# A change to a kernel

A Trainium2 kernel in Tile. Each change is traced through the code before it is run; then its result is given, and at the end why.

## The inputs

From the reference program:

~~~python
D_MODEL = 1024
BATCH = 1
SEQ = 512
DEPTH = 2
POOL_WINDOWS = (2, 4, 8, 16)
POOL_GROUP = 64
POOL_WIDTH = POOL_GROUP * len(POOL_WINDOWS)
ATTN_HEADS = 4
ATTN_HEAD_DIM = 64
ATTN_WIDTH = ATTN_HEADS * ATTN_HEAD_DIM
IDX_HEADS = 8
IDX_DIM = 64
TOPK_MAX = 256
Q_BLOCK = 128
HGRN_HEADS = 4
HGRN_EXPAND = 128
HGRN_HEAD_V = 128
HGRN_KW = HGRN_HEADS * HGRN_EXPAND
HGRN_VW = HGRN_HEADS * HGRN_HEAD_V
HGRN_CHUNK = 64
KEY_MAX = 1.0 - 1e-6
REL_BUCKETS = 32
REL_MAX_DIST = 128
D_FF = 2816
N_SUB = 3
DN_ALPHA = (2 * DEPTH) ** 0.25
DN_BETA = (8 * DEPTH) ** -0.25
LN_EPS = 1e-5
RMS_EPS = 1e-6
MIX_WIDTH = POOL_WIDTH + ATTN_WIDTH + HGRN_VW
MIX_IN_WIDTHS = (POOL_WIDTH, ATTN_WIDTH, ATTN_WIDTH, ATTN_WIDTH, IDX_HEADS * IDX_DIM, IDX_DIM, IDX_HEADS,
                 HGRN_KW, HGRN_KW, HGRN_VW, HGRN_VW, 3 * D_MODEL)
MIX_IN_WIDTH = sum(MIX_IN_WIDTHS)
MIX_SPLITS = tuple(int(s) for s in np.cumsum(MIX_IN_WIDTHS)[:-1])
kernel_name = 'hybrid_pool_dsa_hgrn2_block'
def setup_inputs(seed: int = 0) -> dict:
    key = jax.random.key(seed)
    ks = jax.random.split(key, 16)
    f32 = jnp.float32
    def n(k, shape):
        return jax.random.normal(k, shape, f32)
    x = n(ks[0], (BATCH, SEQ, D_MODEL))
    c = n(ks[1], (BATCH, D_MODEL))
    w_ada = n(ks[2], (DEPTH, D_MODEL, N_SUB * 3 * D_MODEL)) * (0.3 * D_MODEL ** -0.5)
    b_ada = 0.01 * n(ks[3], (DEPTH, N_SUB * 3 * D_MODEL))
    ln_g = 1.0 + 0.02 * n(ks[4], (DEPTH, N_SUB, D_MODEL))
    ln_b = 0.02 * n(ks[5], (DEPTH, N_SUB, D_MODEL))
    ffn_w_in = n(ks[6], (DEPTH, 2, D_MODEL, 2 * D_FF)) * D_MODEL ** -0.5
    ffn_w_out = n(ks[7], (DEPTH, 2, D_FF, D_MODEL)) * (DN_BETA * D_FF ** -0.5)
    mix_w_in = n(ks[8], (DEPTH, D_MODEL, MIX_IN_WIDTH)) * D_MODEL ** -0.5
    pool_w = n(ks[9], (DEPTH, len(POOL_WINDOWS), POOL_GROUP, POOL_GROUP)) * POOL_GROUP ** -0.5
    pool_scale = 1.0 + 0.02 * n(ks[10], (DEPTH, POOL_WIDTH))
    rel_bias = 0.5 * n(ks[11], (REL_BUCKETS, ATTN_HEADS))
    hgrn_lb = 1.0 + 0.1 * n(ks[12], (DEPTH, HGRN_KW))
    hgrn_norm_g = 1.0 + 0.02 * n(ks[13], (DEPTH, HGRN_VW))
    row_scale = jnp.concatenate([jnp.full((POOL_WIDTH,), POOL_WIDTH ** -0.5, f32),
                                 jnp.full((ATTN_WIDTH,), ATTN_WIDTH ** -0.5, f32),
                                 jnp.full((HGRN_VW,), HGRN_VW ** -0.5, f32)])
    w_branch = n(ks[14], (DEPTH, MIX_WIDTH, D_MODEL)) * row_scale[None, :, None]
    w_out = n(ks[15], (DEPTH, D_MODEL, D_MODEL)) * (DN_BETA * D_MODEL ** -0.5)
    return {'x': x, 'c': c, 'w_ada': w_ada, 'b_ada': b_ada, 'ln_g': ln_g, 'ln_b': ln_b,
            'ffn_w_in': ffn_w_in, 'ffn_w_out': ffn_w_out, 'mix_w_in': mix_w_in,
            'pool_w': pool_w, 'pool_scale': pool_scale, 'rel_bias': rel_bias,
            'hgrn_lb': hgrn_lb, 'hgrn_norm_g': hgrn_norm_g, 'w_branch': w_branch, 'w_out': w_out}
def setup_inputs(seed=0):
    import zlib
    import numpy as np
    out = dict(_drawn_inputs(seed))
    spreads = {}
    factors = {'b_ada': 5.652,
     'pool_scale': 8.0,
     'hgrn_lb': 8.0,
     'hgrn_norm_g': 28.593,
     'rel_bias': 3.987}
    for name, (base, spread) in spreads.items():
        noise = np.random.default_rng([zlib.crc32(name.encode()), seed]).standard_normal(out[name].shape)
        drawn = base * np.exp(spread * noise) if base else spread * noise
        out[name] = __import__('jax').numpy.asarray(drawn.astype(out[name].dtype))
    for name, factor in factors.items():
        out[name] = (out[name] * factor).astype(out[name].dtype)
    return out
~~~

## The kernel

This version passes the check below. Parts that the changes do not touch are left out, as marked.

~~~python
import math
from contextlib import ExitStack
import numpy as np
import concourse.bass as bass
import concourse.tile as tile
from concourse import mybir
from concourse._compat import with_exitstack
F32 = mybir.dt.float32
F32R = mybir.dt.float32r
U8 = mybir.dt.uint8
AF = mybir.ActivationFunctionType
ALU = mybir.AluOpType
AX = mybir.AxisListType
P = 128
D = 1024
T = 512
DEPTH = 2
DFF = 2816
KT = D // P
NTOK = T // P
NFF = DFF // P
NH = 4
IH = 8
SLOTS = 75
ALPHA = (2 * DEPTH) ** 0.25
LN_EPS = 1e-5
RMS_EPS = 1e-6
KEY_MAX = 1.0 - 1e-6
IDX_SCALE = (64 ** -0.5) * (8 ** -0.5)
TOPK = 128
HALVES = (slice(0, 64), slice(64, 128))
ADA_EVERY = 17000.0
NEG = -1e30
FAR = -3.0e38
MARK = -3.4e38
BW = 640
C_A, C_Q, C_V, C_QI, C_KI, C_HQ, C_HF, C_HI, C_HG, C_G = 0, 256, 768, 1024, 1536, 1608, 2120, 2632, 3144, 3656
K_ID, K_SUM, K_CM, K_RS, K_RC, K_IW, K_OH = 0, 128, 256, 768, 1280, 1312, 1314
K_MK = K_OH + BW
K_END = K_MK + P + 2 * 256
def shape_constants():
# ... lines 42 to 46 left out
    k[:, K_RS:K_RS + T] = (np.arange(T) % 8 != 0)[None, :]
    for g, w in enumerate((2, 4, 8, 16)):
        r = slice(64 * (g % 2), 64 * (g % 2) + 64)
        k[r, K_RC + 16 * (g // 2):K_RC + 16 * (g // 2) + 16] = 1.0 / np.minimum(np.arange(1, 17), w)
# ... lines 51 to 59 left out
    for n, w in enumerate((8, 16)):
        right = p[(p // w) % 2 == 1]
        lv = (p[:, None] // (2 * w) == right[None, :] // (2 * w)) & ((p[:, None] // w) % 2 == 0)
        m[:, P + 256 * n:P + 256 * (n + 1)] = np.tile(lv, (1, 4))
    return k
class Task:
    def __init__(self, gen, t):
        self.gen, self.t, self.want, self.done = gen, t, None, False
class Pace:
    SLACK = {"V": 2500.0, "S": 2500.0, "G": 4000.0}
    MARGIN = 700.0
    def __init__(self, tc):
        self.tc = tc
        self.clk = {"PE": 0.0, "V": 0.0, "S": 0.0, "G": 0.0}
        self.tasks, self.cur, self.free, self.ticks = [], None, 4, 0
    def cost(self, e, op, n, f32):
        if e == "PE":
            return 147.0 if op == "transpose" else (4.0 * n if f32 else max(n, 256)) / 2.4
        if e == "V":
            return 65.0 + n / (1.92 if op in ("tensor_scalar", "tensor_copy") else 0.96)
        if e == "S":
            return 190.0 + n / 1.4
        return 90.0 + n * (1.0 if op == "tensor_scalar" else 2.2)
    def op(self, e, name, aps, f32, ins):
        n = max(math.prod(a.shape[1:]) for a in aps)
        t0 = self.cur.t if self.cur else self.clk["PE"]
        end = max(self.clk[e], t0) + self.cost(e, name, n, f32)
        self.clk[e] = end
        if self.cur:
            self.cur.t = end + 100.0
            if e == "PE":
                self.tc.keep_in_program_order(ins)
    def spawn(self, gen, delay=0.0):
        task = Task(gen, self.clk["PE"] + delay)
        self.tasks.append(task)
        return task
    def ready(self, task):
        if task.want == "PE":
            return self.clk["PE"] >= task.t + self.MARGIN
        if task.want == "bank":
            return self.free > 0
        if task.want is None:
            return True
        if task.want == "tick":
            return self.ticks > task.seen
        if callable(task.want):
            return task.want()
        return self.clk[task.want] <= self.clk["PE"] + self.SLACK[task.want]
    def step(self, task):
        self.cur = task
        try:
            task.want, task.seen = next(task.gen), self.ticks
        except StopIteration:
            task.done = True
            self.tasks.remove(task)
        self.cur = None
    def tick(self):
        if self.cur is None:
            self.ticks += 1
            for task in list(self.tasks):
                while not task.done and self.ready(task):
                    self.step(task)
    def join(self, *tasks):
        while not all(t.done for t in tasks):
            self.tick()
            if not all(t.done for t in tasks):
                self.clk["PE"] += 200.0
class Paced:
    def __init__(self, pace, eng, name):
        self.pace, self.eng, self.name = pace, eng, name
    def __getattr__(self, op):
        f = getattr(self.eng, op)
        def call(*a, **k):
            ins = f(*a, **k)
            if op != "dma_start":
                out = [k["out"] if "out" in k else a[0]]
                if self.name != "PE":
                    out += [v for v in (*a, *k.values()) if hasattr(v, "shape")]
                self.pace.op(self.name, op, out, self.name == "PE" and a[1].dtype == F32, ins)
            return ins
        return call
@with_exitstack
def kernel_body(
# ... lines 143 to 146 left out
    w_ada: bass.AP,
    b_ada: bass.AP,
    ln_g: bass.AP,
    ln_b: bass.AP,
# ... lines 151 to 155 left out
    rel_bias: bass.AP,
    hgrn_lb: bass.AP,
    hgrn_norm_g: bass.AP,
    w_branch: bass.AP,
# ... lines 160 to 162 left out
):
    nc = tc.nc
    pace = Pace(tc)
    V, S, G, PE = (Paced(pace, e, n) for e, n in ((nc.vector, "V"), (nc.scalar, "S"), (nc.gpsimd, "G"), (nc.tensor, "PE")))
    cp = ctx.enter_context(tc.tile_pool(name="cp", bufs=1))
    wp = ctx.enter_context(tc.tile_pool(name="wp", bufs=SLOTS))
    rp = ctx.enter_context(tc.tile_pool(name="rp", bufs=2))
    hp = ctx.enter_context(tc.tile_pool(name="hp", bufs=3))
    sp = ctx.enter_context(tc.tile_pool(name="sp", bufs=8))
    mp = ctx.enter_context(tc.tile_pool(name="mp", bufs=2))
    pm = ctx.enter_context(tc.tile_pool(name="pm", bufs=4, space=bass.MemoryType.PSUM))
    pq = ctx.enter_context(tc.tile_pool(name="pq", bufs=4, space=bass.MemoryType.PSUM))
    dp = ctx.enter_context(tc.tile_pool(name="dp", bufs=1, space=bass.MemoryType.DRAM))
    def slot(name, dt=F32):
        return wp.tile([P, T], dt, name=name, tag="w")
    def bank(name):
        return pm.tile([P, 512], F32, name=name, tag="mm")
    def sbank(name):
        return pq.tile([P, 512], F32, name=name, tag="sm")
    def claim(name):
        while pace.free == 0:
            yield "bank"
        pace.free -= 1
        return sbank(name)
    def drop():
        pace.free += 1
    def small(w, name):
        return sp.tile([P, w], F32, name=name, tag="s%d" % w)
    kc = cp.tile([P, K_OH], F32, name="kc")
    nc.sync.dma_start(kc[:, 0:K_CM], consts[:, 0:K_CM])
    ident = kc[:, K_ID:K_ID + P]
    cm = kc[:, K_CM:K_CM + T]
    rs_mask = kc[:, K_RS:K_RS + T]
    mk = cp.tile([P, P + 512], U8, name="mk")
    mhalf = cp.tile([P, 4], F32, name="mhalf")
    V.memset(mhalf, -0.5)
    ones = cp.tile([P, 1], F32, name="ones")
    V.memset(ones, 1.0)
    def load_masks():
        nc.sync.dma_start(kc[:, K_CM:K_OH], consts[:, K_CM:K_OH])
        for o in (0, 320):
            mf = slot("mf")
            nc.sync.dma_start(mf[:, 0:320], consts[:, K_MK + o:K_MK + o + 320])
            G.tensor_copy(mk[:, o:o + 320], mf[:, 0:320])
    def rows_T(srcs, n, dst):
        r = slot("rows")
        o = 0
        for ap, m in srcs:
            nc.sync.dma_start(r[o:o + m, 0:P], ap)
            o += m
        def turn():
            ps = sbank("ps_rows")
            PE.transpose(ps[:, 0:n], r[0:n, 0:P], ident[0:n, 0:n])
            tc.keep_in_program_order(V.tensor_copy(dst, ps[:, 0:n]))
        return turn
    condT = cp.tile([P, 8], F32, name="condT")
    rows_T([(c.rearrange("o (r p) -> (o r) p", p=P), 8)], 8, condT)()
    S.activation(condT, condT, AF.Silu)
    badaT = cp.tile([P, 144], F32, name="badaT")
    parT = cp.tile([P, 20], F32, name="parT")
    psT, ngT, lbT = parT[:, 0:4], parT[:, 4:12], parT[:, 12:20]
    def early_params():
        turns = [rows_T([(b_ada[l:l + 1].rearrange("l (r p) -> (l r) p", p=P), 72)], 72, badaT[:, 72 * l:72 * l + 72])
                 for l in range(DEPTH)]
        turns.append(rows_T([(pool_scale.rearrange("l (r p) -> (l r) p", p=P), 4),
                (hgrn_norm_g.rearrange("l (r p) -> (l r) p", p=P), 8),
                (hgrn_lb.rearrange("l (r p) -> (l r) p", p=P), 8)], 20, parT))
        return turns
    modT = {}
    def load_raw(src, k, w, name):
        r = rp.tile([P, k, w], F32, name=name, tag="raw")
        nc.sync.dma_start(r, src.rearrange("(k p) c -> p k c", p=P))
        return r
    def ada_chunk(l, j, q, red):
        acc = slot("ada_acc")
        c0 = j * 3072 + q * 512
        raw = []
        def load():
            k = len(raw)
            if k < KT:
                raw.append(slot("ada_raw"))
                tc.keep_in_program_order(nc.sync.dma_start(raw[k], w_ada[l, k * P:k * P + P, c0:c0 + 512]))
        for k in range(3):
            load()
        t = pace.clk["PE"] + 3000.0
        yield lambda: pace.clk["PE"] >= t
        for k in range(KT):
            load()
            yield "V"
            if k == 0:
                V.tensor_scalar(acc, raw[k], condT[:, 0:1], None, op0=ALU.mult)
            else:
                V.scalar_tensor_tensor(acc, raw[k], condT[:, k:k + 1], acc, op0=ALU.mult, op1=ALU.add)
        tr = slot("ada_tr")
# ... lines 257 to 259 left out
    def ada_sum(l, j, q0, n, red):
        if (l, j) not in modT:
            modT[l, j] = mp.tile([P, 24], F32, name="modT", tag="modT", bufs=4)
# ... lines 263 to 268 left out
        for g in range(4):
            r = slice(32 * g, 32 * g + 32)
            V.tensor_tensor(modT[l, j][r, q0 * 4:(q0 + n) * 4], sums[r, g], badaT[r, o:o + 4 * n], op=ALU.add)
        drop()
    def gate_bc(l, j):
        g = small(8, "gt")
        V.tensor_scalar(g, modT[l, j][:, 16:24], 0.5, 0.5, op0=ALU.mult, op1=ALU.add)
        yield "PE"
        ps = yield from claim("ps_gt")
        PE.transpose(ps[0:8, 0:P], g, ident)
        row = mp.tile([8, P], F32, name="grow", tag="grow")
        S.activation(row, ps[0:8, 0:P], AF.Copy)
        drop()
        d = dp.tile([1, D], F32, name="gd_%d_%d" % (l, j))
        G.dma_start(d.rearrange("o (r p) -> (o r) p", p=P), row)
        gate_d[l, j] = d
    gate_d, ada_t, ada_at = {}, {}, [0.0]
    def ada(l, j, qs):
        red = mp.tile([P, 64], F32, name="red", tag="red")
        q0 = qs[0]
        for q in qs:
            yield lambda: pace.clk["PE"] >= ada_at[0]
            ada_at[0] = pace.clk["PE"] + ADA_EVERY
            yield from ada_chunk(l, j, q, red[:, (q - q0) * 16:(q - q0) * 16 + 16])
            if q in (3, 5):
                yield from ada_sum(l, j, q0, q + 1 - q0, red)
                q0 = 4
        yield from gate_bc(l, j)
    def bcast(row, name):
        res = []
        for h in range(2):
            b = slot(name)
            nc.sync.dma_start(b, row[:, h * 512:h * 512 + 512].broadcast_to([P, 512]))
            res.append(b)
        return res
    def split(src, shape):
        hi = hp.tile(shape, F32R, name="whi", tag="hi")
        lo = hp.tile(shape, F32R, name="wlo", tag="lo")
        S.activation(hi, src, AF.Copy)
        V.tensor_tensor(lo, src, hi.bitcast(F32), op=ALU.subtract)
        return hi, lo
    def split_slot(src, name):
        hi, lo = slot(name + "h", F32R), slot(name + "l", F32R)
        S.activation(hi, src, AF.Copy)
        V.tensor_tensor(lo, src, hi.bitcast(F32), op=ALU.subtract)
        return hi, lo
    def split_rows(src):
        return tuple(zip(*(split_slot(src[:, i], "wk") for i in range(2))))
    def row(w, i, cs):
        return w[i][:, cs] if isinstance(w, tuple) else w[:, i, cs]
    def mm3(ps, st, mv, first, last):
        (sh, sl), (mh, ml) = st, mv
        PE.matmul(ps, sh, mh, start=first, stop=False)
        PE.matmul(ps, sh, ml, start=False, stop=False)
        PE.matmul(ps, sl, mh, start=False, stop=last)
        pace.tick()
    def proj_T(wt, xs, ps, k0=0, nk=KT, tok=slice(0, T)):
        for k in range(k0, k0 + nk):
            mm3(ps, (wt[0][:, k], wt[1][:, k]), (xs[k][0][:, tok], xs[k][1][:, tok]), k == k0, k == k0 + nk - 1)
    def once(f):
        got = []
        def get():
            if not got:
                got.append(f())
            return got[0]
        return get
    def col_units(Wd, c0, n, fns, w=256, raw=None):
        for o in range(0, n, w):
            r = (lambda: raw) if raw is not None else once(lambda o=o: load_raw(Wd[:, c0 + o:c0 + o + min(w, n - o)], KT, min(w, n - o), "raw"))
            for u in range(0, min(w, n - o), P):
                cw = min(P, n - o - u)
                yield (lambda r=r, u=u, cw=cw: split(r()[:, :, u:u + cw], [P, KT, cw])), fns[(o + u) // P]
    def row_units(pairs, nk, Wd, n, w, consume, tail=4):
        for dh in range(n):
            ps, held = [], []
            for k0 in range(0, nk, 4):
                kn = min(4, nk - k0)
                r = once(lambda k0=k0, kn=kn, dh=dh: load_raw(Wd[k0 * P:(k0 + kn) * P, dh * w:dh * w + w], kn, w, "raw_d"))
                for o in range(0, kn, 2):
                    def mm(wt, kb=k0 + o, dh=dh, ps=ps, held=held):
                        if not ps:
                            ps += [bank("ps_d") for _ in range(NTOK)]
                        held.append((kb, wt))
                        if nk - tail <= kb < nk - 2:
                            return
                        for t in range(NTOK):
                            tt = slice(t * P, t * P + P)
                            for kb_, (hi, lo) in held:
                                for i in range(2):
                                    ah, al = pairs[kb_ + i]
                                    mm3(ps[t][:, 0:w], (ah[:, tt], al[:, tt]), (row(hi, i, slice(0, w)), row(lo, i, slice(0, w))), kb_ + i == 0, kb_ + i == nk - 1)
                            if kb == nk - 2:
                                consume(dh, t, ps[t])
                        held.clear()
                    kept = n > 1 and dh == n - 1 and k0 + o >= nk - tail
                    yield (lambda r=r, o=o, kept=kept: split_rows(r()[:, o:o + 2]) if kept else split(r()[:, o:o + 2], [P, 2, w])), mm
    xt = [[None, None] for _ in range(NTOK)]
    def load_x(q):
        for t in range(NTOK):
            if q % 2 == 0:
                xt[t][q // 2] = slot("x")
            c0 = q % 2 * 256
            tc.keep_in_program_order(nc.sync.dma_start(xt[t][q // 2][:, c0:c0 + 256], x[0, t * P:t * P + P, q * 256:q * 256 + 256]))
    modT[0, 0] = mp.tile([P, 24], F32, name="modT", tag="modT", bufs=4)
    gb0 = cp.tile([P, 8], F32, name="gb0")
    raw0 = {}
    def pairs0(a):
        return a.rearrange("p (n c) -> p n c", n=2)
    def load_first(q):
        for k in range(KT):
            raw0[q, k] = slot("ada0")
            tc.keep_in_program_order(nc.sync.dma_start(pairs0(raw0[q, k]),
                                                       pairs0(w_ada[0, k * P:k * P + P, 0:2 * D])[:, :, 256 * q:256 * q + 256]))
    def ada_first(q):
        pin = tc.keep_in_program_order
        acc = slot("ada_acc")
        def chain():
            for k in range(KT):
                pin(V.tensor_scalar(acc, raw0[q, k], condT[:, k:k + 1], None, op0=ALU.mult) if k == 0 else
                    V.scalar_tensor_tensor(acc, raw0[q, k], condT[:, k:k + 1], acc, op0=ALU.mult, op1=ALU.add))
        def finish():
            ps, mod = sbank("ps_ada"), modT[0, 0]
            for r in range(4):
                pin(PE.matmul(ps[:, r:r + 1], acc[:, r * P:r * P + P], ones, start=True, stop=True))
            pin(V.tensor_tensor(pairs0(mod[:, 0:16])[:, :, 2 * q:2 * q + 2], pairs0(ps[:, 0:4]),
                                pairs0(badaT[:, 0:16])[:, :, 2 * q:2 * q + 2], op=ALU.add))
            pin(V.tensor_scalar(gb0[:, 2 * q:2 * q + 2], mod[:, 8 + 2 * q:10 + 2 * q], 1.0, None, op0=ALU.add))
        return chain, finish
    load_first(0)
    param_turns = early_params()
    lnT = cp.tile([P, 96], F32, name="lnT")
    omlb = cp.tile([P, 8], F32, name="omlb")
    def late_params():
        load_masks()
        rows_T([(ln_g.rearrange("l j (r p) -> (l j r) p", p=P), 48), (ln_b.rearrange("l j (r p) -> (l j r) p", p=P), 48)], 96, lnT)()
        pin = tc.keep_in_program_order
        mx, e, sm = small(4, "lbm"), small(8, "lbe"), small(4, "lbs")
        pin(V.tensor_tensor(mx, lbT[:, 0:4], lbT[:, 4:8], op=ALU.max))
        for l in range(DEPTH):
            pin(V.tensor_tensor(e[:, 4 * l:4 * l + 4], lbT[:, 4 * l:4 * l + 4], mx, op=ALU.subtract))
        pin(S.activation(e, e, AF.Exp))
        pin(V.tensor_tensor(sm, e[:, 0:4], e[:, 4:8], op=ALU.add))
        pin(V.reciprocal(sm, sm))
        for l in range(DEPTH):
            pin(V.tensor_tensor(e[:, 4 * l:4 * l + 4], e[:, 4 * l:4 * l + 4], sm, op=ALU.mult))
        pin(V.tensor_tensor(sm, e[:, 0:4], e[:, 4:8], op=ALU.add))
        pin(V.tensor_tensor(omlb[:, 4:8], sm, e[:, 0:4], op=ALU.subtract))
        pin(V.tensor_tensor(omlb[:, 0:4], e[:, 0:4], e[:, 0:4], op=ALU.subtract))
        pin(V.tensor_scalar(omlb, omlb, -1.0, 1.0, op0=ALU.mult, op1=ALU.add))
    bias_r = dp.tile([NH, BW], F32, name="bias_r")
    bias_d = dp.tile([NH, P * BW], F32, name="bias_d")
    def make_bias():
        oh = [slot("oh"), slot("oh2")]
        nc.sync.dma_start(oh[0][0:32, :], consts[0:32, K_OH:K_OH + 512])
        nc.sync.dma_start(oh[1][0:32, 0:P], consts[0:32, K_OH + 512:K_OH + 640])
        rb = mp.tile([32, NH], F32, name="rb", tag="rb", bufs=1)
        nc.sync.dma_start(rb, rel_bias)
        pace.cur.t += 5000.0
        for n, (o, w) in enumerate(((0, 512), (512, 128))):
            yield "PE"
            ps = yield from claim("ps_rb")
            PE.matmul(ps[0:NH, 0:w], rb, oh[n][0:32, 0:w], start=True, stop=True)
            sb = slot("rbo")
            S.activation(sb[0:NH, 0:w], ps[0:NH, 0:w], AF.Copy)
            drop()
            nc.sync.dma_start(bias_r[:, o:o + w], sb[0:NH, 0:w])
        for h in range(NH):
            nc.sync.dma_start(bias_d[h].rearrange("(p f) -> p f", f=BW), bias_r[h:h + 1, :].broadcast_to([P, BW]))
    def prep_scales(l, j):
        gb = small(16, "gb")
        mod = modT[l, j]
        o = (l * 3 + j - 1) * 8
        V.scalar_tensor_tensor(gb[:, 0:8], mod[:, 8:16], 1.0, lnT[:, o:o + 8], op0=ALU.add, op1=ALU.mult)
        V.scalar_tensor_tensor(gb[:, 8:16], mod[:, 8:16], 1.0, lnT[:, 48 + o:56 + o], op0=ALU.add, op1=ALU.mult)
        V.tensor_tensor(gb[:, 8:16], gb[:, 8:16], mod[:, 0:8], op=ALU.add)
        return gb
    def prep_half(gb, xs, half, ks=range(KT)):
        for k2 in ks[::2]:
# ... lines 447 to 449 left out
            for k in (k2, k2 + 1):
                for t in range(2):
                    PE.transpose(ps[:, (k - k2) * 256 + t * P:(k - k2) * 256 + t * P + P],
                                 xt[2 * half + t][k // 4][:, (k % 4) * P:(k % 4) * P + P], ident)
            for k in (k2, k2 + 1):
                hm = mp.tile([P, 256], F32, name="hm", tag="hm", bufs=4)
                pv = ps[:, (k - k2) * 256:(k - k2) * 256 + 256]
                if k % 2:
                    S.activation(hm, pv, AF.Identity, scale=gb[:, k:k + 1], bias=gb[:, 8 + k:9 + k])
                else:
                    V.tensor_scalar(hm, pv, gb[:, k:k + 1], gb[:, 8 + k:9 + k], op0=ALU.mult, op1=ALU.add)
                hh, ll = (a[:, half * 256:half * 256 + 256] for a in xs[k])
                S.activation(hh, hm, AF.Copy)
                V.tensor_tensor(ll, hm, hh.bitcast(F32), op=ALU.subtract)
            drop()
            pace.cur.t = t0
    nxt = {}
    def begin_next(l, j, half):
        l, j = (l, j + 1) if j < 2 else (l + 1, 0)
        if l == DEPTH:
            return
        if half == 0:
            if (l, j) in ada_t:
                pace.join(ada_t[l, j])
            xs = [(slot("xh", F32R), slot("xl", F32R)) for _ in range(KT)]
            nxt[l, j] = [xs, prep_scales(l, j)]
        xs, gb = nxt[l, j][0:2]
        nxt[l, j].append(pace.spawn(prep_half(gb, xs, half), max(0.0, max(pace.clk["V"], pace.clk["G"]) - pace.clk["PE"])))
    def entry(l, j, xs, units, evict):
        ws, pss = [], []
        def first(wt, i):
            if i == 0:
                xs.extend(nxt[l, j][0])
                pace.join(nxt[l, j][2])
            ws.append(wt)
            pss.append(bank("ps_e"))
            m = wt[0].shape[2]
            proj_T(wt, xs, pss[i][0:m, 0:256], tok=slice(0, 256))
            if i == len(units) - 1:
                pace.join(nxt[l, j][3])
                for n, w in enumerate(ws):
                    m = w[0].shape[2]
                    proj_T(w, xs, pss[n][0:m, 256:512], tok=slice(256, 512))
                    evict(n, pss[n])
        for i, (sp_, _) in enumerate(units):
            yield sp_, (lambda wt, i=i: first(wt, i))
    def entry0(xs, Wd, raws, evict):
        pin = tc.keep_in_program_order
        rawx = [[slot("rawx").rearrange("p (k c) -> p k c", k=4) for _ in range(2)] for _ in range(2)]
        def load_w(q):
            rows = slice(256 * q, 256 * q + 256)
            for o, r in zip((0, DFF), raws):
                pin(nc.sync.dma_start(r[:, 2 * q:2 * q + 2], Wd[rows, o:o + 256].rearrange("(k p) c -> p k c", p=P)))
            for o, r in zip((256, DFF + 256), rawx):
                pin(nc.sync.dma_start(r[q // 2][:, q % 2 * 2:q % 2 * 2 + 2], Wd[rows, o:o + P].rearrange("(k p) c -> p k c", p=P)))
        load_x(0)
        load_w(0)
        for q in range(1, 4):
            load_first(q)
            load_x(q)
            load_w(q)
        pss = [bank("ps_e") for _ in range(4)] + [sbank("ps_e") for _ in range(2)]
        xs.extend((slot("xh", F32R), slot("xl", F32R)) for _ in range(KT))
        ws = []
        for n in range(3):
            ws.append([(a[:, 0:4], a[:, 4:8]) for a in (hp.tile([P, KT, P], F32R, name="w" + t, tag=t) for t in ("hi", "lo"))])
        for n in range(3):
            ws.append([[slot("we", F32R).rearrange("p (k c) -> p k c", k=4) for _ in range(2)] for _ in range(2)])
        steps = [ada_first(q) for q in range(4)]
        pxs = {}
        def transposed(k):
            pxs[k] = sbank("ps_x")
            for t in range(NTOK):
                pin(PE.transpose(pxs[k][:, t * P:t * P + P], xt[t][k // 4][:, (k % 4) * P:(k % 4) * P + P], ident))
        def modulated(q):
            for k in (2 * q, 2 * q + 1):
                a = slot("hm")
                pin(S.activation(a, pxs[k], AF.Identity, scale=gb0[:, k:k + 1], bias=modT[0, 0][:, k:k + 1]))
                pin(S.activation(xs[k][0], a, AF.Copy))
                pin(V.tensor_tensor(xs[k][1], a, xs[k][0].bitcast(F32), op=ALU.subtract))
        def weights(q):
            kr = slice(q % 2 * 2, q % 2 * 2 + 2)
            for n, (hi, lo) in enumerate(ws):
                src = raws[n % 2][:, 2 * q:2 * q + 2, n // 2 * P:n // 2 * P + P] if n < 4 else rawx[n % 2][q // 2][:, kr]
                pin(S.activation(hi[q // 2][:, kr], src, AF.Copy))
                pin(V.tensor_tensor(lo[q // 2][:, kr], src, hi[q // 2][:, kr].bitcast(F32), op=ALU.subtract))
        def products(k, ns):
            for n in ns:
                hi, lo = (a[k // 4][:, k % 4] for a in ws[n])
                for i, (a, b) in enumerate(((hi, xs[k][0]), (lo, xs[k][0]), (hi, xs[k][1]))):
                    pin(PE.matmul(pss[n], a, b, start=k == 0 and i == 0, stop=k == KT - 1 and i == 2))
        steps[0][0]()
        for turn in param_turns:
            turn()
        steps[0][1]()
        transposed(0)
        transposed(1)
        for q in range(4):
            modulated(q)
            weights(q)
            if q < 3:
                steps[q + 1][0]()
            products(2 * q, range(6))
            products(2 * q + 1, range(3))
            if q < 3:
                steps[q + 1][1]()
                transposed(2 * q + 2)
                transposed(2 * q + 3)
            products(2 * q + 1, range(3, 6))
        for n in range(6):
            evict(n, pss[n])
        late_params()
    def affine(l, j):
        l, j = (l, j - 1) if j else (l - 1, 2)
        if l < 0:
            return
        gr = bcast(ln_g[l, j:j + 1], "lng")
        br = bcast(ln_b[l, j:j + 1], "lnb")
        yield
        for h in range(2):
            for t in range(NTOK):
                for r, op in ((gr, ALU.mult), (br, ALU.add)):
                    tc.keep_in_program_order(V.tensor_tensor(xt[t][h], xt[t][h], r[h], op=op))
                yield
    def beside(units, gen):
        def go(mm):
            def f(wt):
                mm(wt)
                next(gen, None)
            return f
        for sp_, mm in units:
            yield sp_, go(mm)
    def finish(t, mv, rstd, gr, br):
        nb = small(1, "nb")
        V.scalar_tensor_tensor(nb, mv[:, 0:1], -1.0, rstd, op0=ALU.mult, op1=ALU.mult)
        a, b = xt[t]
        S.activation(b, b, AF.Identity, scale=rstd, bias=nb)
        e = V if t == NTOK - 1 else G
        e.tensor_tensor(b, b, gr[1], op=ALU.mult)
        V.scalar_tensor_tensor(a, a, mv[:, 0:1], gr[0], op0=ALU.subtract, op1=ALU.mult)
        V.scalar_tensor_tensor(a, a, rstd, br[0], op0=ALU.mult, op1=ALU.add)
        e.tensor_tensor(b, b, br[1], op=ALU.add)
        for h in range(2):
            nc.sync.dma_start(out[0, t * P:t * P + P, h * 512:h * 512 + 512], xt[t][h])
    def residual_norm(l, j):
        stats, gate, fin = {}, [], []
        final = l == DEPTH - 1 and j == 2
        def consume(dh, t, ps):
            if not gate:
                gate.extend(bcast(gate_d.pop((l, j)), "gate"))
            if t not in stats:
                stats[t] = mp.tile([P, 2, 6], F32, name="stats", tag="stats", bufs=4)
                if final and not fin:
                    fin.extend((bcast(ln_g[l, j:j + 1], "lng"), bcast(ln_b[l, j:j + 1], "lnb")))
            tmp = slot("tmp")
            V.tensor_tensor(tmp, ps, gate[dh], op=ALU.mult)
            V.scalar_tensor_tensor(xt[t][dh], xt[t][dh], ALPHA, tmp, op0=ALU.mult, op1=ALU.add)
            V.bn_stats(out=stats[t][:, dh, :], in_=xt[t][dh])
            if dh == 1:
                mv = small(2, "mv")
# ... lines 610 to 616 left out
                for h in range(2):
                    V.tensor_scalar(xt[t][h], xt[t][h], mv[:, 0:1], rstd, op0=ALU.subtract, op1=ALU.mult)
                if t % 2:
                    begin_next(l, j, t // 2)
        return consume
    def ffn(l, f, background):
        j = 2 * f
        xs, hT, gate_ps = [], [], {}
        W1, W2 = ffn_w_in[l, f], ffn_w_out[l, f]
        def evict(n, ps):
            if n == 0:
                background()
            if n % 2 == 0:
                gate_ps[n // 2] = ps
                return
            s = slot("s")
            S.activation(s, gate_ps.pop(n // 2), AF.Silu)
            V.tensor_tensor(s, s, ps, op=ALU.mult)
            hT.append(split_slot(s, "h"))
        def run(n):
            def mm(wt):
                ps = bank("ps_f")
                proj_T(wt, xs, ps)
                evict(n, ps)
            return mm
        units = []
        raws = (None, None) if l + j else [rp.tile([P, KT, 256], F32, name="raw", tag="raw") for _ in range(2)]
        for i in (range(0, NFF, 2) if l + j else range(3, NFF, 2)):
            m = min(2, NFF - i)
            g, u = (list(col_units(W1, o + i * P, m * P, [run(2 * (i + a) + b) for a in range(m)])) for b, o in enumerate((0, DFF)))
            units += [v for pair in zip(g, u) for v in pair]
        if l + j:
            yield from entry(l, j, xs, units[0:3], evict)
        else:
            entry0(xs, W1, raws, evict)
        yield from units[3 if l + j else 0:]
        yield from beside(row_units(hT, NFF, W2, 2, 512, residual_norm(l, j), 6), affine(l, j))
    def mixer(l):
        xs = []
        W = mix_w_in[l]
        st = {}
        kiT, qiT, qT, kT, iv, hq, ya, yb, yc = [], [], [], [], [], {}, [], [], []
        tasks = {}
        def run(fn):
            def mm(wt):
                ps = bank("ps_m")
                m = wt[0].shape[2]
                proj_T(wt, xs, ps[0:m])
                fn(ps)
            return mm
        def take_ki(ps):
            wi, kh, kl = slot("wi"), slot("kih", F32R), slot("kil", F32R)
            S.activation(wi[64:72], ps[64:72], AF.Copy)
            for r in HALVES:
                S.activation(kh[r], ps[0:64], AF.Copy)
            for r in HALVES:
                V.tensor_tensor(kl[r], ps[0:64], kh[0:64].bitcast(F32), op=ALU.subtract)
            kiT.extend((wi, kh, kl))
            st["wiN"] = mp.tile([P, NTOK, IH], F32, name="wiN", tag="wiN")
        def take_qi(ps):
            for o, r in enumerate(HALVES):
                q = slot("qiT", F32R)
                S.activation(q[r], ps[r], AF.Copy)
                V.tensor_tensor(q[HALVES[1 - o]], ps[r], q[r].bitcast(F32), op=ALU.subtract)
                qiT.append(q)
            if len(qiT) == IH:
                tasks["idx"] = pace.spawn(indexer(st, *kiT, qiT), 600.0)
        def take_qk(n, ps):
            if n < 2:
                for o, r in enumerate(HALVES):
                    q = slot("qT", F32R)
                    S.activation(q[r], ps[r], AF.Copy, scale=0.125)
                    V.scalar_tensor_tensor(q[HALVES[1 - o]], ps[r], 0.125, q[r].bitcast(F32), op0=ALU.mult, op1=ALU.subtract)
                    qT.append(q)
                return
            for r in HALVES:
                kh, kl = slot("kh", F32R), slot("kl", F32R)
                for r2 in HALVES:
                    S.activation(kh[r2], ps[r], AF.Copy)
                for r2 in HALVES:
                    V.tensor_tensor(kl[r2], ps[r], kh[r].bitcast(F32), op=ALU.subtract)
                kT.append((kh, kl))
            if n == 3:
                tasks["att"] = pace.spawn(attention(l, qT, kT, st, tasks["idx"], yb))
        def take_v(dh, t, ps):
            if t == 0:
                st["v"] = [slot("vN"), slot("vN2")]
            S.activation(st["v"][t // 2][:, (t % 2) * 256:(t % 2) * 256 + 256], ps[:, 0:256], AF.Copy)
        def take_i(dh, t, ps):
            v = slot("iv")
            S.activation(v, ps, AF.Copy)
            iv.append(v)
        def take_h(kind, h, ps):
            o = slot("hproj")
            S.activation(o, ps, AF.Sigmoid if kind == "f" else AF.Silu, scale=-1.0 if kind == "f" else 1.0)
            hq[kind, h] = o
            if kind == "f":
                tasks[h] = pace.spawn(hgrn_head(l, h, hq["q", h], o, hq["g", h], iv, yc), 600.0)
        def take_a(g2, ps):
            a = slot("a")
            S.activation(a, ps, AF.Copy)
            tasks["a", g2] = pace.spawn(pool_branch(l, g2, a, ya), 600.0)
        gates = {}
        def take_g(d, b, ps):
            g = slot("gate")
            S.activation(g, ps, AF.Tanh, scale=0.5)
            gates[d, b] = g
        merged, ys, aff = [], [], affine(l, 1)
        def branch(d):
            def mm(wt):
                if not ys:
                    pace.join(*tasks.values())
                    ys.extend(ya + yb + [y for _, y in sorted(yc, key=lambda y: y[0])])
                m = None
                for b, (k0, nk) in enumerate(((0, 2), (2, 2), (4, 4))):
                    ps = bank("ps_br")
                    proj_T(wt, ys, ps, k0=k0, nk=nk)
# ... lines 734 to 737 left out
                    m = g
                merged.append(split_slot(m, "mg"))
                next(aff)
            return mm
        def gate_units(i):
            for b in range(3):
                yield from col_units(W, C_G + b * D + i * 256, 256,
                                     [run(lambda ps, d=2 * i + o, b=b: take_g(d, b, ps)) for o in range(2)])
        first = list(col_units(W, C_KI, 72, [None])) + list(col_units(W, C_QI, 512, [run(take_qi)] * 4))
        yield from entry(l, 1, xs, first[0:3], lambda n, ps: take_ki(ps) if n == 0 else take_qi(ps))
        yield from first[3:]
        yield from row_units(xs, KT, W[:, C_HI:C_HI + 512], 1, 512, take_i)
        for h2 in range(2):
            for kind, base in (("q", C_HQ), ("g", C_HG), ("f", C_HF)):
                yield from col_units(W, base + h2 * 256, 256,
                                     [run(lambda ps, kind=kind, h=2 * h2 + o: take_h(kind, h, ps)) for o in range(2)])
        yield from col_units(W, C_A, 256, [run(lambda ps, g2=g2: take_a(g2, ps)) for g2 in range(2)])
        yield from row_units(xs, KT, W[:, C_V:C_V + 256], 1, 256, take_v)
        yield from col_units(W, C_Q, 512, [run(lambda ps, n=n: take_qk(n, ps)) for n in range(4)])
        yield from gate_units(0)
        yield from gate_units(1)
        for i in range(4):
            yield from col_units(w_branch[l], i * 256, 256, [branch(2 * i), branch(2 * i + 1)])
            if i + 2 < 4:
                yield from gate_units(i + 2)
        yield from beside(row_units(merged, KT, w_out[l], 2, 512, residual_norm(l, 1), 6), aff)
    def indexer(st, wi, kh, kl, qiT):
        t0 = pace.cur.t
# ... lines 766 to 773 left out
        for b in range(1, NTOK):
            w = (b + 1) * P
            sc = sel[b]
            for h in range(IH):
# ... lines 778 to 780 left out
                ps = yield from claim("ps_sc")
                for i, kk in enumerate((kh, kl)):
                    PE.matmul(ps[:, 0:w], qiT[h][:, b * P:b * P + P], kk[:, 0:w], start=i == 0, stop=i == 1)
                r = slot("relu")
                S.activation(r[:, 0:w], ps[:, 0:w], AF.Relu)
                drop()
                V.scalar_tensor_tensor(sc[:, 0:w], r[:, 0:w], st["wiN"][:, b, h:h + 1], cm[:, T - w:T] if h == 0 else sc[:, 0:w],
                                       op0=ALU.mult, op1=ALU.add)
        for r in range(TOPK // 8):
# ... lines 790 to 798 left out
    def hgrn_head(l, h, qf, sg, sgate, iv, yc):
        om = omlb[:, 4 * l + h:4 * l + h + 1]
        A = slot("lf")
        yield "V"
        V.tensor_scalar(A, sg, om, KEY_MAX, op0=ALU.mult, op1=ALU.min)
        S.activation(A, A, AF.Ln, scale=-1.0, bias=1.0)
# ... lines 805 to 807 left out
        V.tensor_tensor_scan(A, rs_mask, A, 0.0, op0=ALU.mult, op1=ALU.add)
# ... lines 809 to 812 left out
        S.activation(Ek, Eq, AF.Exp, scale=-1.0)
        S.activation(Eq, Eq, AF.Exp)
        yield "V"
        V.tensor_tensor(Eq, Eq, qf, op=ALU.mult)
        V.tensor_tensor(Ek, Ek, key, op=ALU.mult)
# ... lines 818 to 830 left out
        def halves(a, m):
            return a.rearrange("p (b two m) -> p b two m", two=2, m=m)
# ... lines 833 to 898 left out
        on = slot("on")
# ... lines 900 to 910 left out
    def pool_branch(l, g2, a, ya):
# ... lines 912 to 927 left out
        pw = mp.tile([P, P], F32, name="pw", tag="pw")
# ... lines 929 to 934 left out
        PE.matmul(pp, pw, d, start=True, stop=True)
        y = slot("yap")
        S.activation(y, pp, AF.Copy, scale=psT[:, 2 * l + g2:2 * l + g2 + 1])
# ... lines 938 to 1000 left out
                def chain():
                    if l == 0:
                        yield from ada(0, 0, (4, 5))
                        yield from make_bias()
                    yield from ada(l, 1, range(6))
                ada_t[l, 1] = pace.spawn(chain())
                def after():
                    yield lambda: ada_t[l, 1].done
                    yield from ada(l, 2, range(6))
# ... lines 1010 to 1013 left out
    def trunk():
        for l in range(DEPTH):
            yield from ffn(l, 0, background(l, 0))
            yield from mixer(l)
            yield from ffn(l, 1, background(l, 1))
    held = None
# ... lines 1020 to 1023 left out
        held = (wt, mm)
    held[1](held[0])
_INS = ['x', 'c', 'w_ada', 'b_ada', 'ln_g', 'ln_b', 'ffn_w_in', 'ffn_w_out', 'mix_w_in', 'pool_w', 'pool_scale',
        'rel_bias', 'hgrn_lb', 'hgrn_norm_g', 'w_branch', 'w_out']
_OUTS = [((1, 512, 1024), 'float32')]
def kernel(**inputs):
# ... lines 1030 to 1036 left out
    for name, a in arrays.items():
        args.append(nc.dram_tensor(name, a.shape, mybir.dt.from_np(a.dtype), kind="ExternalInput").ap())
    for i, (shape, dtype) in enumerate(_OUTS):
        dt = mybir.dt.from_np(np.dtype(dtype))
        args.append(nc.dram_tensor(f"out_{i}_dram", shape, dt, kind="ExternalOutput").ap())
# ... lines 1042 to 1047 left out
~~~

## The check

Each version is built for the chip and then run in the instruction-level simulator with its race detector on. The run must end, and the outputs must be finite and agree with the reference within bounds. A version can fail by a data race, a semaphore race, a deadlock, NaN or inf, wrong values, a read of memory that it has not written, or a refusal by the build. The simulator fills memory that was never written with NaN and refuses most reads of bytes that still belong to an earlier tile. Tile gives a tile its slot at its first write; tiles of one tag take their slots in the order in which the code first writes them, while other ready work may be reordered; a deadlock over slots is found when the kernel is built.

## Change 1, to the kernel above

~~~diff
--- before.py
+++ after.py
@@ -204,11 +204,11 @@
             mf = slot("mf")
             nc.sync.dma_start(mf[:, 0:320], consts[:, K_MK + o:K_MK + o + 320])
             G.tensor_copy(mk[:, o:o + 320], mf[:, 0:320])
-    def rows_T(srcs, n, dst):
+    def rows_T(srcs, n, dst, queue=nc.sync):
         r = slot("rows")
         o = 0
         for ap, m in srcs:
-            nc.sync.dma_start(r[o:o + m, 0:P], ap)
+            queue.dma_start(r[o:o + m, 0:P], ap)
             o += m
         def turn():
             ps = sbank("ps_rows")
@@ -222,11 +222,11 @@
     parT = cp.tile([P, 20], F32, name="parT")
     psT, ngT, lbT = parT[:, 0:4], parT[:, 4:12], parT[:, 12:20]
     def early_params():
-        turns = [rows_T([(b_ada[l:l + 1].rearrange("l (r p) -> (l r) p", p=P), 72)], 72, badaT[:, 72 * l:72 * l + 72])
+        turns = [rows_T([(b_ada[l:l + 1].rearrange("l (r p) -> (l r) p", p=P), 72)], 72, badaT[:, 72 * l:72 * l + 72], nc.gpsimd)
                  for l in range(DEPTH)]
         turns.append(rows_T([(pool_scale.rearrange("l (r p) -> (l r) p", p=P), 4),
                 (hgrn_norm_g.rearrange("l (r p) -> (l r) p", p=P), 8),
-                (hgrn_lb.rearrange("l (r p) -> (l r) p", p=P), 8)], 20, parT))
+                (hgrn_lb.rearrange("l (r p) -> (l r) p", p=P), 8)], 20, parT, nc.gpsimd))
         return turns
     modT = {}
     def load_raw(src, k, w, name):
@@ -363,12 +363,12 @@
                     kept = n > 1 and dh == n - 1 and k0 + o >= nk - tail
                     yield (lambda r=r, o=o, kept=kept: split_rows(r()[:, o:o + 2]) if kept else split(r()[:, o:o + 2], [P, 2, w])), mm
     xt = [[None, None] for _ in range(NTOK)]
-    def load_x(q):
+    def load_x(q, queue=nc.sync):
         for t in range(NTOK):
             if q % 2 == 0:
                 xt[t][q // 2] = slot("x")
             c0 = q % 2 * 256
-            tc.keep_in_program_order(nc.sync.dma_start(xt[t][q // 2][:, c0:c0 + 256], x[0, t * P:t * P + P, q * 256:q * 256 + 256]))
+            tc.keep_in_program_order(queue.dma_start(xt[t][q // 2][:, c0:c0 + 256], x[0, t * P:t * P + P, q * 256:q * 256 + 256]))
     modT[0, 0] = mp.tile([P, 24], F32, name="modT", tag="modT", bufs=4)
     gb0 = cp.tile([P, 8], F32, name="gb0")
     raw0 = {}
@@ -394,13 +394,14 @@
                                 pairs0(badaT[:, 0:16])[:, :, 2 * q:2 * q + 2], op=ALU.add))
             pin(V.tensor_scalar(gb0[:, 2 * q:2 * q + 2], mod[:, 8 + 2 * q:10 + 2 * q], 1.0, None, op0=ALU.add))
         return chain, finish
+    param_turns = early_params()
     load_first(0)
-    param_turns = early_params()
     lnT = cp.tile([P, 96], F32, name="lnT")
     omlb = cp.tile([P, 8], F32, name="omlb")
     def late_params():
         load_masks()
         rows_T([(ln_g.rearrange("l j (r p) -> (l j r) p", p=P), 48), (ln_b.rearrange("l j (r p) -> (l j r) p", p=P), 48)], 96, lnT)()
+    def lower_bounds():
         pin = tc.keep_in_program_order
         mx, e, sm = small(4, "lbm"), small(8, "lbe"), small(4, "lbs")
         pin(V.tensor_tensor(mx, lbT[:, 0:4], lbT[:, 4:8], op=ALU.max))
@@ -496,14 +497,14 @@
     def entry0(xs, Wd, raws, evict):
         pin = tc.keep_in_program_order
         rawx = [[slot("rawx").rearrange("p (k c) -> p k c", k=4) for _ in range(2)] for _ in range(2)]
-        def load_w(q):
+        def load_w(q, queue=nc.sync):
             rows = slice(256 * q, 256 * q + 256)
             for o, r in zip((0, DFF), raws):
-                pin(nc.sync.dma_start(r[:, 2 * q:2 * q + 2], Wd[rows, o:o + 256].rearrange("(k p) c -> p k c", p=P)))
+                pin(queue.dma_start(r[:, 2 * q:2 * q + 2], Wd[rows, o:o + 256].rearrange("(k p) c -> p k c", p=P)))
             for o, r in zip((256, DFF + 256), rawx):
-                pin(nc.sync.dma_start(r[q // 2][:, q % 2 * 2:q % 2 * 2 + 2], Wd[rows, o:o + P].rearrange("(k p) c -> p k c", p=P)))
-        load_x(0)
-        load_w(0)
+                pin(queue.dma_start(r[q // 2][:, q % 2 * 2:q % 2 * 2 + 2], Wd[rows, o:o + P].rearrange("(k p) c -> p k c", p=P)))
+        load_x(0, nc.scalar)
+        load_w(0, nc.scalar)
         for q in range(1, 4):
             load_first(q)
             load_x(q)
@@ -522,46 +523,58 @@
             for t in range(NTOK):
                 pin(PE.transpose(pxs[k][:, t * P:t * P + P], xt[t][k // 4][:, (k % 4) * P:(k % 4) * P + P], ident))
         def modulated(q):
-            for k in (2 * q, 2 * q + 1):
+            lows = [lambda lo=lo, src=src, hi=hi: pin(V.tensor_tensor(lo, src, hi.bitcast(F32), op=ALU.subtract)) for hi, lo, src in parts[q]]
+            for f in lows[0:3]:
+                f()
+            for i, k in enumerate((2 * q, 2 * q + 1)):
                 a = slot("hm")
                 pin(S.activation(a, pxs[k], AF.Identity, scale=gb0[:, k:k + 1], bias=modT[0, 0][:, k:k + 1]))
                 pin(S.activation(xs[k][0], a, AF.Copy))
                 pin(V.tensor_tensor(xs[k][1], a, xs[k][0].bitcast(F32), op=ALU.subtract))
+                if i == 0:
+                    for f in lows[3:]:
+                        f()
+        parts = {}
         def weights(q):
             kr = slice(q % 2 * 2, q % 2 * 2 + 2)
+            parts[q] = []
             for n, (hi, lo) in enumerate(ws):
                 src = raws[n % 2][:, 2 * q:2 * q + 2, n // 2 * P:n // 2 * P + P] if n < 4 else rawx[n % 2][q // 2][:, kr]
-                pin(S.activation(hi[q // 2][:, kr], src, AF.Copy))
-                pin(V.tensor_tensor(lo[q // 2][:, kr], src, hi[q // 2][:, kr].bitcast(F32), op=ALU.subtract))
+                h, l = hi[q // 2][:, kr], lo[q // 2][:, kr]
+                pin(S.activation(h, src, AF.Copy))
+                parts[q].append((h, l, src))
         def products(k, ns):
-            for n in ns:
-                hi, lo = (a[k // 4][:, k % 4] for a in ws[n])
-                for i, (a, b) in enumerate(((hi, xs[k][0]), (lo, xs[k][0]), (hi, xs[k][1]))):
-                    pin(PE.matmul(pss[n], a, b, start=k == 0 and i == 0, stop=k == KT - 1 and i == 2))
+            for j in range(3):
+                for n in ns:
+                    hi, lo = (a[k // 4][:, k % 4] for a in ws[n])
+                    a, b = ((hi, xs[k][0]), (lo, xs[k][0]), (hi, xs[k][1]))[j]
+                    pin(PE.matmul(pss[n], a, b, start=k == 0 and j == 0, stop=k == KT - 1 and j == 2))
         steps[0][0]()
         for turn in param_turns:
             turn()
+        transposed(0)
         steps[0][1]()
-        transposed(0)
         transposed(1)
+        weights(0)
         for q in range(4):
             modulated(q)
-            weights(q)
             if q < 3:
+                weights(q + 1)
                 steps[q + 1][0]()
             products(2 * q, range(6))
-            products(2 * q + 1, range(3))
+            products(2 * q + 1, range(4 if q < 3 else 6))
             if q < 3:
+                transposed(2 * q + 2)
                 steps[q + 1][1]()
-                transposed(2 * q + 2)
                 transposed(2 * q + 3)
-            products(2 * q + 1, range(3, 6))
+                products(2 * q + 1, range(4, 6))
         for n in range(6):
             evict(n, pss[n])
         late_params()
     def affine(l, j):
         l, j = (l, j - 1) if j else (l - 1, 2)
         if l < 0:
+            lower_bounds()
             return
         gr = bcast(ln_g[l, j:j + 1], "lng")
         br = bcast(ln_b[l, j:j + 1], "lnb")
~~~

### Trace

1. The diff, hunk by hunk.
 - `rows_T` gains `queue=nc.sync`. It loads the `rows` slot (tag "w").
 - `early_params` passes `nc.gpsimd` for the loads behind `badaT` and `parT`.
 - `load_x` gains `queue`. It writes `xt` slots (tag "w").
 - `early_params()` now runs before `load_first(0)`.
 - `late_params` is cut in two. Its arithmetic becomes `lower_bounds` (tags s4, s8, tile `omlb`).
 - `load_w` gains `queue`. The first `load_x` and `load_w` go to `nc.scalar`.
 - `weights(q)` keeps only the ScalarE copies. The VectorE residuals move into `modulated(q)` through `parts`.
 - `products` loops the term `j` outside the bank `n`.
 - The driver loop puts `transposed(0)` before `steps[0][1]()`, runs `weights` one trip ahead, and splits products 4/2 instead of 3/3.
 - `affine` calls `lower_bounds()` when `l < 0`.

2. Queues. Are the new issuers legal for these transfers? All are F32 to F32 with no transpose or accumulate. The Trainium skill's DMA page ties transpose to SP/ACT, and cast and accumulate to GpSimd. Plain copies may come from any of the three. The default `queue=nc.sync` is bound after `nc = tc.nc`.

3. Can two queues collide on one tile? `load_x(0, nc.scalar)` writes `xt[t][0][:, 0:256]` and `load_x(1)` on sync writes columns 256:512. `load_w(0, nc.scalar)` writes `r[:, 0:2]` and `load_w(1)` writes `r[:, 2:4]`. For `rawx[.][0]` the ranges are 0:2 and 2:4. They are disjoint, and Tile tracks each reader against its writers. The ranges close this.

4. Do the ACT DMAs block ScalarE? They are pinned ahead of `weights(0)`, and their slots are fresh: 2 `raw` buffers, 4 `xt`, 2 `rawx`. The only earlier ScalarE work is the `condT` Silu, which is not pinned. Nothing these DMAs need comes from a later ScalarE instruction.

5. Tag "w", 75 slots, in first-write order: cond rows 1, param rows 3, `raw0[0]` 8, `xt` 4, `rawx` 2, `raw0[1]` 8, `raw0[2]` 8, `xt` 4, `rawx` 2, `raw0[3]` 8. That makes 48 without any release.
 Then `ada_acc` 49; `weights(0)` first-writes three `we` hi tiles, 52; `modulated(0)` adds two `hm`, four `xs` and three `we` lo, 61; the second `acc` makes 62. Trip q=1 adds two `hm` and four `xs`, 68, then `weights(2)` three, 71, and one `acc`, 72. In trip q=2 `modulated(2)` adds nine, 81, passing 75.
 Does a release it needs lie behind it? `raw0[0]` (8) is freed by chain 0, `raw0[1]` by chain 1, the rows by their turns and old `hm` by VectorE. All of these are earlier instructions, so at least 20 slots are back. No cycle.

6. PSUM tag "sm", 4 slots. Order: cond rows, three `ps_rows`, `pxs[0]`, `ps_ada`, `pxs[1]`, `pss[4]`, `pss[5]`.
 `pxs[0]` to `pss[4]` take banks freed by the four row copies. `pss[5]` takes the bank of `pxs[0]` or of `ps_ada`, released by `modulated(0)` or by the VectorE add. The three param-row copies sit behind `steps[0][0]()` on VectorE, which needs only `raw0[0]` and `condT`.
 Middle trip, q=0 to 1: `pss[4]` and `pss[5]` stay held. `transposed(2)` takes a free bank once `pxs[0]` has been read; `ps_ada` takes another; `transposed(3)` must wait for the `ps_ada` add. That add is pinned on VectorE after chain 1 and needs PE matmuls placed before `transposed(3)`. Nothing VectorE runs before it needs `transposed(3)`. Two fixed plus two cycling makes four, so the tag never needs a fifth.

7. Does `finish` read `badaT` before it is written? `for turn in param_turns: turn()` still precedes `steps[0][1]()`. `modulated(0)` reads `gb0` and `modT[0, 0]` columns 0 and 1, written there by q=0; later trips get theirs from `steps[q + 1][1]()`, before `modulated(q + 1)`.

8. `parts` and the lambdas. Is a late-bound variable a danger? `lambda lo=lo, src=src, hi=hi` binds each at creation, and the tuple `(h, l, src)` unpacks as `hi, lo, src`. `parts` is created before any call, and `weights(0)` precedes `modulated(0)`; `weights(q + 1)` precedes the next trip. `lows[0:3]` plus `lows[3:]` issue all six residuals.
 The residuals read `src` and `hi` after the ScalarE copy, a dependency Tile turns into a wait.

9. Are the weights complete when `products` reads them? k=2q reads `a[k // 4][:, k % 4]`; q//2 equals k//4 and `kr` covers k%4 for 2q and 2q+1. Last trip: `products(6, ...)` and `products(7, range(6))` read `weights(3)`, run in trip 2, and residuals issued in `modulated(3)`.

10. Accumulation. Start is `k == 0 and j == 0`, issued once per bank in `products(0, range(6))`. With `j` outside, the other banks' matmuls fall between, but each `pss[n]` is its own bank. The Trainium skill's PSUM page says `first_mm` clears only the bank it writes, over its quadrants. For k=1, banks 0–3 come first, then `range(4, 6)`; k=7 covers six with stop at j=2. Each bank gets 24 products, as before.

11. Is `lower_bounds` reached, once, and early enough? `affine` is a generator, so its body starts on the first `next(gen, None)` in `beside`. `affine(0, 0)` gives l=-1; no other call does: `affine(0, 1)` gives (0,0), `affine(0, 2)` (0,1), `affine(1, 0)` (0,2). The call comes after the first `row_units` unit of the first ffn. The bare return ends in `next(gen, None)`, which tolerates it.
 The only printed reader of `omlb` is `hgrn_head`, spawned by `take_h` in the mixer, later in program order. `lbT` was written by the third turn.

12. Do its tiles block? s4 takes two of 8 buffers and s8 one; `gate_bc` takes one s8 each and frees it after its transpose. The Exp writes `e` in place between pinned VectorE operations, all in dependency order. Its clock shift is about a dozen short operations, so paced tasks may interleave slightly differently; the left-out lines of `ada_chunk` and `prep_half` prevent counting that exactly, but the slot and bank guards remain.

13. Weighing. No printed line shows a missing writer, an overlapping write or a slot cycle. The riskiest new access is `hgrn_head` reading `omlb` after its computation moved into `affine`; `lower_bounds()` under `if l < 0`, driven by `beside` in the first ffn, closes it. Next is `transposed(2 * q + 3)` waiting on the `ps_ada` bank, closed by step 6. The forecast is a pass, with residual risk in shifted pacing.

Verdict before the run: it passes the check (chance of passing: 86 in 100).

### Result

The version passed the check. It also gave the right result on a Trainium2 chip.

## Why change 1 passed

A near version deadlocked:

~~~text
DeadlockException: Deadlock detected!
Tile pw_13933 (needed by I-13934, InstMemset from kernel.py::133) is waiting for a slot of tag 'pw' (without tag= or offset=, a tile's tag is its name) of pool 'mp' (bufs=2); all of that tag's slots are held by pw_4693, pw_4870.
Tile raw_632 (needed by I-633, InstDMACopy from kernel.py::234) is waiting for a slot of tag 'raw' (without tag= or offset=, a tile's tag is its name) of pool 'rp' (bufs=2); all of that tag's slots are held by raw_127, raw_128.
Tile ps_ada_373 (needed by I-374, InstMatmult from kernel.py::133) is waiting for a slot of tag 'sm' of pool 'pq' (bufs=4); all of that tag's slots are held by ps_e_225, ps_e_226, ps_x_363, ps_x_368.
[cut]
~~~

From that version to this one:

~~~diff
--- before.py
+++ after.py
@@ -554,6 +554,6 @@
             turn()
         transposed(0)
+        steps[0][1]()
         transposed(1)
-        steps[0][1]()
         weights(0)
         for q in range(4):
@@ -566,6 +566,6 @@
             if q < 3:
                 transposed(2 * q + 2)
+                steps[q + 1][1]()
                 transposed(2 * q + 3)
-                steps[q + 1][1]()
                 products(2 * q + 1, range(4, 6))
         for n in range(6):
~~~

The riskiest place is tag "sm", with four PSUM slots. Once `products` has begun, `pss[4]` and `pss[5]` stay held until `evict`, so two slots serve everything else. Each trip with `q < 3` asks for three more tiles: `transposed(2 * q + 2)`, the `ps_ada` of `steps[q + 1][1]()`, and `transposed(2 * q + 3)`.

The passing order puts `steps[q + 1][1]()` between the transposes. `ps_ada` takes the second free slot, and the pinned VectorE add into `mod` frees it without needing the later transpose. `transposed(2 * q + 3)` then takes that slot.

The near version ran both transposes first. Its message names the holders: `ps_e_225`, `ps_e_226`, `ps_x_363`, `ps_x_368`, with `ps_ada_373` waiting. From `ps_x_363` to `ps_ada_373` the numbers step by five, which fits one tile and four transposes for each `ps_x`. A `ps_x` is freed only by the `modulated(q + 1)` activation, which reads `gb0` and `modT[0, 0]` columns that this same `finish` writes after its matmuls. That closes the cycle; the trip is likely q=0. The `raw` and `pw` waits are likely downstream.

The rule, slots granted at first write in code order, comes from the stated Tile behaviour; the bank count and holders come from the message.

The trace in hindsight. The forecast was right. Step 6 decided it: two slots fixed by `pss[4]` and `pss[5]`, two cycling, and "`transposed(3)` must wait for the `ps_ada` add", which does not depend on `transposed(3)`. That is the exact place where the near version locked. Recounted: 48 loaded slots and 81 first writes by the end of `modulated(2)`, with 20 freed by four rows and two `raw0` sets; 24 products per bank; twelve operations in `lower_bounds`. Step 12 rested partly on left-out lines of `ada_chunk` and `prep_half`; the pass settles its pacing doubt for this build, and the chip run agrees on the values.

To carry over. When PE work is reordered around a nearly full PSUM tag, list the tiles held at each first write and check that the next tile's slot is freed without needing a result of that same waiting tile.
